# A change to a kernel

A Trainium2 kernel in raw Bass. Each change is traced through the code before it is run; then its result is given, and at the end why.

## The inputs

From the reference program:

~~~python
D_MODEL = 1024
BATCH = 1
SEQ = 256
DEPTH = 2
CHUNK = 64
MIX_DIM = D_MODEL
MLA_HEADS = 8
MLA_NOPE = 64
MLA_ROPE = 32
MLA_V = 64
Q_LORA = 384
KV_LORA = 256
Q_BLOCK = 128
ROPE_THETA = 10000.0
CA_HEADS = 8
CA_HEAD_DIM = 64
LEFT_CHUNKS = 8
REL_CLIP = 128
FFN_DIM = 3584
N_EXPERTS = 8
TOP_K = 2
EXPERT_BLOCK = 256
EPS = 1e-6
NEG_INF = -1e30
CA_DIM = CA_HEADS * CA_HEAD_DIM
IN_SPLITS = (Q_LORA, KV_LORA, MLA_ROPE, CA_DIM, CA_DIM, CA_DIM)
IN_DIM = sum(IN_SPLITS)
N_DENSE = (DEPTH + 1) // 2
N_MOE = DEPTH // 2
kernel_name = 'hybrid_mla_chunkattn_moe_encoder'
_drawn_inputs = setup_inputs
def setup_inputs(seed: int = 0) -> dict:
    key = jax.random.key(seed)
    ks = jax.random.split(key, 20)
    nrm = lambda k, shape, fan: jax.random.normal(k, shape, jnp.float32) * (fan ** -0.5)
    gain = lambda k, shape: 1.0 + 0.02 * jax.random.normal(k, shape, jnp.float32)
    return {
        'x': jax.random.normal(ks[0], (BATCH, SEQ, D_MODEL), jnp.float32),
        'attn_norm': gain(ks[1], (DEPTH, D_MODEL)),
        'w_in': nrm(ks[2], (DEPTH, D_MODEL, IN_DIM), D_MODEL),
        'q_norm': gain(ks[3], (DEPTH, Q_LORA)),
        'w_uq': nrm(ks[4], (DEPTH, Q_LORA, MLA_HEADS * (MLA_NOPE + MLA_ROPE)), Q_LORA),
        'kv_norm': gain(ks[5], (DEPTH, KV_LORA)),
        'w_ukv': nrm(ks[6], (DEPTH, KV_LORA, MLA_HEADS * (MLA_NOPE + MLA_V)), KV_LORA),
        'rel_bias': 0.1 * jax.random.normal(ks[7], (DEPTH, CA_HEADS, 2 * REL_CLIP + 1), jnp.float32),
        'w_out': nrm(ks[8], (DEPTH, MIX_DIM, D_MODEL), MIX_DIM),
        'ffn_norm': gain(ks[9], (DEPTH, D_MODEL)),
        'dense_w1': nrm(ks[10], (N_DENSE, D_MODEL, FFN_DIM), D_MODEL),
        'dense_w3': nrm(ks[11], (N_DENSE, D_MODEL, FFN_DIM), D_MODEL),
        'dense_w2': nrm(ks[12], (N_DENSE, FFN_DIM, D_MODEL), FFN_DIM),
        'w_router': nrm(ks[13], (N_MOE, D_MODEL, N_EXPERTS), D_MODEL),
        'moe_w1': nrm(ks[14], (N_MOE, N_EXPERTS, D_MODEL, FFN_DIM), D_MODEL),
        'moe_w3': nrm(ks[15], (N_MOE, N_EXPERTS, D_MODEL, FFN_DIM), D_MODEL),
        'moe_w2': nrm(ks[16], (N_MOE, N_EXPERTS, FFN_DIM, D_MODEL), FFN_DIM),
        'final_norm': gain(ks[17], (D_MODEL,)),
    }
def setup_inputs(seed=0):
    import zlib
    import numpy as np
    out = dict(_drawn_inputs(seed))
    spreads = {}
    factors = {'attn_norm': 4.894,
     'q_norm': 8.0,
     'kv_norm': 4.668,
     'rel_bias': 2.89,
     'final_norm': 8.228,
     'ffn_norm': 2.887}
    for name, (base, spread) in spreads.items():
        noise = np.random.default_rng([zlib.crc32(name.encode()), seed]).standard_normal(out[name].shape)
        drawn = base * np.exp(spread * noise) if base else spread * noise
        out[name] = __import__('jax').numpy.asarray(drawn.astype(out[name].dtype))
    for name, factor in factors.items():
        out[name] = (out[name] * factor).astype(out[name].dtype)
    return out
~~~

## The kernel

This version passes the check below. Parts that the changes do not touch are left out, as marked.

~~~python
from contextlib import ExitStack
import concourse.bass as bass
import numpy as np
from concourse import mybir
F32 = mybir.dt.float32
F32R = mybir.dt.float32r
I32 = mybir.dt.int32
ALU = mybir.AluOpType
ACT = mybir.ActivationFunctionType
AX = mybir.AxisListType
P = 128
D = 1024
SEQ = 256
TB = SEQ // P
DC = D // P
DEPTH = 2
Q_LORA, KV_LORA, ROPE = 384, 256, 32
LATENT = Q_LORA + KV_LORA
LC = LATENT // P
QC = Q_LORA // P
HEADS, HD, NOPE = 8, 64, 64
QK_MLA = NOPE + ROPE
CA = HEADS * HD
IN_DIM = LATENT + ROPE + 3 * CA
CA_Q, CA_K, CA_V = LATENT + ROPE, LATENT + ROPE + CA, LATENT + ROPE + 2 * CA
HALF = ROPE // 2
CHUNK = 64
REL = 128
FFN = 3584
EXPERTS = 8
EPS = 1e-6
NEG = -1e30
TILE = 2048
N_IN = 4
REST = IN_DIM - N_IN * 512
ATTN_TILES = 2 * N_IN + 1 + 2 + 1 + 4
UNIT = 512
UNITS = FFN // UNIT
UNIT_TILES = 6
FFN_TILES = UNIT_TILES * UNITS
RAW, HI, LO = 6, 3, 3
LEAD = 3
HEAD_STEPS = 2 * HEADS
W_OUT_ORDER = [(0, 1), (0, 0), (1, 0), (1, 1)]
SCORES = P + SEQ
NORMS = 5
PERIOD = 3 * P
PASS_SLOTS = P
C_ID, C_MASK, C_TRI, C_ONE, C_IOTA = 0, P, P + SCORES, 2 * P + SCORES, 3 * P + SCORES
C_COS = C_IOTA + P
C_SIN = C_COS + TB * HALF
C_ALL = C_SIN + TB * HALF
FIRST_TILE = {"attn0": 0, "ffn0": ATTN_TILES, "attn1": ATTN_TILES + FFN_TILES,
              "moe": 2 * ATTN_TILES + FFN_TILES}
def build(nc, t, out):
    with ExitStack() as ctx:
        def sb(name, shape, dt=F32):
            return ctx.enter_context(nc.sbuf_tensor(name, shape, dt))
        def sem(name):
            return ctx.enter_context(nc.semaphore(name))
# ... lines 61 to 64 left out
        xn = sb("xn", [P, TB, D])
        xT_hi = sb("xT_hi", [P, DC, SEQ], F32R)
        xT_lo = sb("xT_lo", [P, DC, SEQ], F32R)
        z = sb("z", [P, TB, IN_DIM])
        uT_hi = sb("uT_hi", [P, LC, SEQ], F32R)
        uT_lo = sb("uT_lo", [P, LC, SEQ], F32R)
# ... lines 71 to 85 left out
        n_ms = sb("n_ms", [P, TB])
        n_sd = sb("n_sd", [P, TB])
        n_inv = sb("n_inv", [P, NORMS, TB])
        l_ss = sb("l_ss", [P, 4])
        l_ms = sb("l_ms", [P, 4])
        l_sd = sb("l_sd", [P, 4])
# ... lines 92 to 97 left out
        chosen = sb("chosen", [P, TB, EXPERTS + 1])
        gates = sb("gates", [P, TB, EXPERTS + 1])
        pos = sb("pos", [P, TB, EXPERTS + 1])
        full = sb("full", [P, 2])
        full_i = sb("full_i", [P, 1], I32)
        ps = ctx.enter_context(nc.psum_tensor("ps", [P, 8, 512], F32))
        ext_dram = nc.dram_tensor("ext_dram", [DEPTH * HEADS, P * PERIOD], F32, kind="Internal").ap()
        ident = const[:, C_ID:C_ID + P]
        mask = const[:, C_MASK:C_MASK + SCORES]
        tri = const[:, C_TRI:C_TRI + P]
        ones = const[:, C_ONE:C_ONE + P]
        iota = const[:, C_IOTA:C_IOTA + P]
# ... lines 110 to 112 left out
        z_flat = z[:, :, :].rearrange("p b n -> p (b n)")
        silu = z_flat[:, 0:2 * UNIT].rearrange("p (b n) -> p b n", b=TB)
        hid = z_flat[:, 2 * UNIT:4 * UNIT].rearrange("p (b n) -> p b n", b=TB)
        junk = z_flat[:, 0:4 * UNIT].rearrange("p (h b n) -> p h b n", h=2, b=TB)
        y_sb = z_flat[:, 4 * UNIT:4 * UNIT + D]
        pick = z_flat[:, 6 * UNIT:6 * UNIT + SEQ].rearrange("p (b s) -> p b s", b=TB)
        pickT = z_flat[:, 6 * UNIT + SEQ:6 * UNIT + 2 * SEQ]
        landed = [sem(f"landed{i}") for i in range(RAW)]
        hi_ready = sem("hi_ready")
        lo_ready = sem("lo_ready")
# ... lines 123 to 136 left out
        norm_inv = sem("norm_inv")
# ... lines 138 to 140 left out
        xn_ready = sem("xn_ready")
# ... lines 142 to 147 left out
        tr_done = sem("tr_done")
        tr_hi = sem("tr_hi")
        tr_lo = sem("tr_lo")
# ... lines 151 to 179 left out
        gate_exp = sem("gate_exp")
        chosen_done = sem("chosen_done")
        pos_done = sem("pos_done")
        routed = sem("routed")
        pos_moved = sem("pos_moved")
        pick_done = sem("pick_done")
        ga_done = sem("ga_done")
        ga_hi = sem("ga_hi")
        ga_lo = sem("ga_lo")
        st_done = sem("st_done")
        st_out = sem("st_out")
        y_out = sem("y_out")
        sct_done = sem("sct_done")
        x_acc = sem("x_acc")
        dve_step = sem("dve_step")
# ... lines 195 to 216 left out
        def round_hi(act, n, step=0):
            act.wait_ge(landed[n % RAW], 16 * (n // RAW + 1) + 16 * (UNIT_TILES // RAW) * step)
            if n >= HI:
                act.wait_ge(used, n - HI + 1 + UNIT_TILES * step)
            w = width(n)
            nc.scalar.activation(w_hi[:, n % HI, 0:w], raw[:, n % RAW, 0:w], ACT.Copy).then_inc(hi_ready, 1)
        def split_lo(dve, n, step=0):
            dve.wait_ge(hi_ready, n + 1 + UNIT_TILES * step)
            if n >= LO:
                dve.wait_ge(used, n - LO + 1 + UNIT_TILES * step)
            w = width(n)
            nc.vector.tensor_tensor(w_lo[:, n % LO, 0:w], raw[:, n % RAW, 0:w],
                                    w_hi[:, n % HI, 0:w].bitcast(F32), ALU.subtract).then_inc(lo_ready, 1)
        def multiplied(eng, n, step=0):
            eng.wait_ge(used, n + 1 + UNIT_TILES * step)
# ... lines 232 to 235 left out
        def bank(b, n=512):
            return ps[:, b, 0:n]
        half_cols = [slice(0, D // 2), slice(D // 2, D)]
        tok = [slice(b * P, (b + 1) * P) for b in range(TB)]
        HEAD_ORDER = [(True, h) for h in range(HEADS)] + [(False, h) for h in range(HEADS)]
        def head_dims(ca):
            return HD if ca else QK_MLA
        EXPERT_STEPS = UNITS
        MOE = FIRST_TILE["moe"]
        DENSE_UNITS = TB * UNITS
        def passes(emit, eng, p):
            it0 = p * EXPERTS
            emit(eng, it0, True, False)
            with eng.Fori(it0 + 1, it0 + EXPERTS - 1) as it:
                emit(eng, it, False, False)
            emit(eng, it0 + EXPERTS - 1, False, True)
# ... lines 252 to 291 left out
                def of(name):
                    return t[name][0, bass.ds(e, 1)].rearrange("e a b -> (e a) b")
# ... lines 294 to 310 left out
        def _(pool):
            def load_gain(k):
                src = [t["attn_norm"][0:1], t["ffn_norm"][0:1], t["attn_norm"][1:2], t["ffn_norm"][1:2], t["final_norm"]][k]
                if k:
                    pool.wait_ge(xg_ready, 4 * k)
                pool.dma_start(gain[:, :], src.to_broadcast([P, D])).then_inc(gain_in, 16)
            def load_lat_gain(layer):
                if layer:
                    pool.wait_ge(lat_ready, 4 * layer)
                pool.dma_start(lat_gain[:, 0:Q_LORA], t["q_norm"][layer:layer + 1].to_broadcast([P, Q_LORA])).then_inc(lat_gain_in, 16)
                pool.dma_start(lat_gain[:, Q_LORA:LATENT], t["kv_norm"][layer:layer + 1].to_broadcast([P, KV_LORA])).then_inc(lat_gain_in, 16)
            def load_bias(layer):
                if layer:
                    pool.wait_ge(sc_out, HEAD_STEPS * layer)
                for first, base, n in ((0, 2 * REL - 1, P), (P, REL - 1, SEQ)):
                    e = ext_dram[layer * HEADS:(layer + 1) * HEADS, base:base + 1]
                    src = bass.AP(e.tensor, e.offset, [[PERIOD - 1, P], [P * PERIOD, HEADS], [1, n]])
                    pool.dma_start(bias[:, :, first:first + n], src).then_inc(bias_in, 16)
                pool.wait_ge(bias_in, 32 * (layer + 1))
                for diagonal in (0, 2 * P):
                    nc.gpsimd.memset(bias[0:CHUNK, :, diagonal + CHUNK:diagonal + P], NEG).then_inc(bias_ready, 1)
            load_gain(0)
            load_lat_gain(0)
            pool.dma_start(ext[:, REL - 1:PERIOD], t["rel_rev"][:, 0:2 * REL + 1]).then_inc(rel_in, 16)
            pool.dma_start(wr[:, :, :], t["w_router"][0].rearrange("(k p) e -> p k e", p=P)).then_inc(router_in, 16)
            pool.wait_ge(rel_in, 16)
            nc.gpsimd.tensor_copy(ext[:, 0:REL - 1], ext[:, REL - 1:REL].to_broadcast([DEPTH * HEADS, REL - 1])).then_inc(ext_done, 1)
            pool.wait_ge(ext_done, 1)
            rows = bass.AP(ext[:, :].tensor, ext[:, :].offset, [ext[:, :].ap[0], [0, P], [1, PERIOD]])
            pool.dma_start(ext_dram.rearrange("h (r d) -> h r d", r=P), rows).then_inc(ext_out, 16)
            pool.wait_ge(ext_out, 16)
            load_bias(0)
            load_gain(1)
            load_gain(2)
            load_lat_gain(1)
            load_bias(1)
            load_gain(3)
            load_gain(4)
        @block.scalar
        def _(act):
            def squares(k, h, acc=0):
                if k == 0:
                    act.wait_ge(x_in[h], 16)
                elif k < NORMS - 1:
                    act.wait_ge(x_updated, 4 * (k - 1) + TB * (h + 1))
                for b in range(TB):
                    if k == NORMS - 1:
                        act.wait_ge(x_acc, acc + TB * h + b + 1)
                    nc.scalar.activation(junk[:, h, b, :], x[:, b, half_cols[h]], ACT.Square,
                                         accum_out=n_ss[:, h, b:b + 1]).then_inc(norm_ss, 1)
            def root(k):
                act.wait_ge(norm_ms, k + 1)
                nc.scalar.activation(n_sd[:, :], n_ms[:, :], ACT.Sqrt).then_inc(norm_sd, 1)
            def transposed_hi(k, h):
                for g in (2 * h, 2 * h + 1):
                    act.wait_ge(tr_done, 4 * k + g + 1)
                    nc.scalar.activation(xT_hi[:, 2 * g:2 * g + 2, :], bank(4 * (k % 2) + g), ACT.Copy).then_inc(tr_hi, 1)
            def attention(layer):
# ... lines 369 to 407 left out
                def kv_copy(g):
                    for b in range(TB):
                        kv = bank(4 + 2 * g + b).rearrange("p (h c) -> p h c", c=2 * HD)
                        nc.scalar.activation(k_mla[:, b, 4 * g:4 * g + 4, 0:NOPE], kv[:, :, 0:HD], ACT.Copy)
                        v = v_mla[:, b, :].rearrange("p (h c) -> p h c", c=HD)
                        nc.scalar.activation(v[:, 4 * g:4 * g + 4, :], kv[:, :, HD:2 * HD], ACT.Copy).then_inc(kv_out, 1)
                multiplied(act, n0 + 2 * N_IN + 3)
                for s in range(HEAD_STEPS + 4):
                    i = HEAD_STEPS * layer + s
                    if s < HEAD_STEPS:
# ... lines 418 to 451 left out
                squares(next_norm, 1)
                transposed_hi(next_norm, 1)
                root(next_norm)
            def ffn(n, step, u0, blocks, extra=None, cut=False, xtra_end=None, k_norm=None, ending=None):
                def silu_of(f, st=None):
                    multiplied(act, n + 1 if st is None else n + 5, step if st is None else st)
                    for b in range(blocks):
                        act.wait_ge(hid_done, u0 + blocks * f + b + 1 - blocks) if not _is_zero(u0, f) else None
                        scale = 1.0 if k_norm is None else n_inv[:, k_norm, b:b + 1]
                        nc.scalar.activation(silu[:, b, :], bank(b), ACT.Silu, scale=scale).then_inc(silu_done, 1)
                def hidden_hi(f):
                    for b in range(blocks):
                        act.wait_ge(ht_done, u0 + blocks * f + b + 1)
                        nc.scalar.activation(uT_hi[:, 0:4, tok[b]],
                                             bank(2 + b).rearrange("p (k s) -> p k s", s=P), ACT.Copy).then_inc(ht_hi, 1)
                round_hi(act, n + 3, step)
                if k_norm is not None:
                    act.wait_ge(norm_inv, k_norm + 1)
                silu_of(0)
                for j in (4, 5, 6):
                    round_hi(act, n + j, step)
                if extra:
                    extra()
                hidden_hi(0)
                def unit(f, st, tail):
                    round_hi(act, n + 7, st)
                    round_hi(act, n + 8, st)
                    silu_of(f, st)
                    for j in (9, 10, 11, 12)[:4 - tail]:
                        round_hi(act, n + j, st)
                    hidden_hi(f)
                with act.Fori(1, UNITS - 1) as f:
                    unit(f, step + f - 1, 0)
                unit(UNITS - 1, step + UNITS - 2, 1 if cut else 0)
                if xtra_end:
                    xtra_end()
                if ending:
                    ending(lambda j: round_hi(act, n + 7 + j, step + UNITS - 1))
                elif not cut:
                    round_hi(act, n + 7, step + UNITS - 1)
                    round_hi(act, n + 8, step + UNITS - 1)
            def gathered_hi(it):
                for g in range(2):
                    act.wait_ge(ga_done, 2 * it + g + 1)
                    nc.scalar.activation(xT_hi[:, 4 * g:4 * g + 4, 0:P], bank(1 + 2 * g).rearrange("p (k s) -> p k s", s=P),
                                         ACT.Copy).then_inc(ga_hi, 1)
            def expert(act, it, first, last):
                def pick_copy():
                    if not first:
                        act.wait_ge(sct_done, 4 * it)
                    act.wait_ge(st_done, it + 1)
                    nc.scalar.activation(pickT, ps[:, 6, 0:SEQ], ACT.Copy).then_inc(st_out, 1)
                def gather_next():
                    if not last:
                        gathered_hi(it + 1)
                ffn(MOE, EXPERT_STEPS * it, DENSE_UNITS + UNITS * it, 1, extra=pick_copy, cut=last, xtra_end=gather_next)
                if last:
                    nc.scalar.activation(n_sd[:, :], n_ms[:, :], ACT.Sqrt)
                act.wait_ge(y_half, it + 2)
                if not first:
                    act.wait_ge(sct_done, 4 * it)
                for g in range(2):
                    if g == 1:
                        multiplied(act, MOE + 5, EXPERT_STEPS * it + UNITS - 1)
                    nc.scalar.activation(y_sb[:, 512 * g:512 * g + 512], bank(4 + g), ACT.Copy).then_inc(y_out, 1)
            def renew(round_next):
                round_next(0)
                squares(2, 0)
                transposed_hi(2, 0)
                round_next(1)
                squares(2, 1)
                transposed_hi(2, 1)
                root(2)
# ... lines 525 to 534 left out
            act.wait_ge(router_in, 16)
            nc.scalar.activation(wr_parts[:, :, 0, :], wr[:, :, :], ACT.Copy).then_inc(rw_hi, 1)
            attention(1)
            act.wait_ge(gate_exp_in, 1)
            nc.scalar.activation(r1[:, 5, :], r1[:, 4, :], ACT.Exp).then_inc(gate_exp, 1)
            gathered_hi(0)
            passes(expert, act, 0)
            act.wait_ge(routed, 1)
            more = act.value_load(full_i[0:1, 0:1], min_val=0, max_val=1)
            with act.If(more == 1):
# ... lines 545 to 558 left out
        def _(dve):
            chain = [0]
            def link(ins):
                chain[0] += 1
                ins.then_inc(dve_step, 1)
                dve.wait_ge(dve_step, chain[0])
# ... lines 565 to 702 left out
            def ffn(n, step, u0, blocks, extra=None, cut=False, xtra_end=None, mid=None, k_norm=None, ending=None):
                def hidden(f, st=None):
                    multiplied(dve, n + 3 if st is None else n + 7, step if st is None else st)
                    for b in range(blocks):
                        dve.wait_ge(silu_done, u0 + blocks * f + b + 1)
                        if not _is_zero(u0, f):
                            dve.wait_ge(ht_done, u0 + blocks * f + b + 1 - blocks)
                        if k_norm is None:
                            ins = nc.vector.tensor_tensor(hid[:, b, :], bank(2 + b), silu[:, b, :], ALU.mult)
                        else:
                            ins = nc.vector.scalar_tensor_tensor(hid[:, b, :], bank(2 + b), n_inv[:, k_norm, b:b + 1],
                                                                 silu[:, b, :], ALU.mult, ALU.mult)
                        ins.then_inc(hid_done, 1)
                def hidden_lo(f):
                    for b in range(blocks):
                        dve.wait_ge(ht_hi, u0 + blocks * f + b + 1)
                        nc.vector.tensor_tensor(uT_lo[:, 0:4, tok[b]], bank(2 + b).rearrange("p (k s) -> p k s", s=P),
                                                uT_hi[:, 0:4, tok[b]].bitcast(F32), ALU.subtract).then_inc(ht_lo, 1)
                for j in (3, 4, 5, 6):
                    split_lo(dve, n + j, step)
                hidden(0)
                if extra:
                    extra()
                hidden_lo(0)
                def unit(f, st, tail):
                    for j in (7, 8, 9, 10):
                        split_lo(dve, n + j, st)
                    hidden(f, st)
                    for j in (11, 12)[:2 - tail]:
                        split_lo(dve, n + j, st)
                    hidden_lo(f)
                with dve.Fori(1, UNITS - 1) as f:
                    unit(f, step + f - 1, 0)
                if mid:
                    mid()
                unit(UNITS - 1, step + UNITS - 2, 1 if cut else 0)
                if xtra_end:
                    xtra_end()
                if ending:
                    ending(lambda j: split_lo(dve, n + 7 + j, step + UNITS - 1))
                elif not cut:
                    split_lo(dve, n + 7, step + UNITS - 1)
                    split_lo(dve, n + 8, step + UNITS - 1)
            def route():
                L, idx, first, left = (rt[:, i] for i in range(4))
                oh1, oh2, tmp = (rt[:, i] for i in range(4, 7))
                io = bass.AP(iota.tensor, iota.offset, [iota.ap[0], [0, TB], [1, EXPERTS]])
                def per_token(i):
                    v = r1[:, i, :]
                    return bass.AP(v.tensor, v.offset, [v.ap[0], v.ap[1], [0, EXPERTS]])
                dve.wait_ge(logit_done, 1)
                for b in range(TB):
                    ins = nc.vector.tensor_scalar(tmp[:, b, :], ps[:, b, EXPERTS:2 * EXPERTS], n_inv[:, 3, b:b + 1], None, ALU.mult)
                link(ins)
                for b in range(TB):
                    ins = nc.vector.scalar_tensor_tensor(L[:, b, :], ps[:, b, 0:EXPERTS], n_inv[:, 3, b:b + 1], tmp[:, b, :],
                                                         ALU.mult, ALU.add)
                link(ins)
                def top(src, value, onehot):
                    link(nc.vector.tensor_reduce(r1[:, value, :], src, AX.X, ALU.max))
                    link(nc.vector.tensor_tensor(tmp, src, per_token(value), ALU.is_equal))
                    link(nc.vector.scalar_tensor_tensor(idx, tmp, -float(EXPERTS), io, ALU.mult, ALU.add))
                    link(nc.vector.tensor_reduce(r1[:, 2, :], idx, AX.X, ALU.min))
                    link(nc.vector.tensor_tensor(onehot, idx, per_token(2), ALU.is_equal))
                top(L, 0, oh1)
                link(nc.vector.tensor_scalar(first, oh1, -1.0, 1.0, ALU.mult, ALU.add))
                link(nc.vector.tensor_tensor(left, L, first, ALU.mult))
                link(nc.vector.scalar_tensor_tensor(left, oh1, -3e38, left, ALU.mult, ALU.add))
                top(left, 1, oh2)
                link(nc.vector.tensor_tensor(chosen[:, :, 0:EXPERTS], oh1, oh2, ALU.add))
                nc.vector.memset(chosen[:, :, EXPERTS:EXPERTS + 1], 0.0).then_inc(chosen_done, 1)
                nc.vector.tensor_tensor(r1[:, 4, :], r1[:, 1, :], r1[:, 0, :], ALU.subtract).then_inc(gate_exp_in, 1)
                dve.wait_ge(gate_exp, 1)
                link(nc.vector.tensor_scalar(r1[:, 6, :], r1[:, 5, :], 1.0, None, ALU.add))
                link(nc.vector.reciprocal(r1[:, 7, :], r1[:, 6, :]))
                link(nc.vector.tensor_tensor(r1[:, 3, :], r1[:, 5, :], r1[:, 7, :], ALU.mult))
                link(nc.vector.tensor_tensor(tmp, oh1, per_token(7), ALU.mult))
                link(nc.vector.tensor_tensor(first, oh2, per_token(3), ALU.mult))
                link(nc.vector.tensor_tensor(gates[:, :, 0:EXPERTS], tmp, first, ALU.add))
                dve.wait_ge(pos_done, 1)
                nc.vector.memset(pos[:, :, EXPERTS:EXPERTS + 1], 0.0)
                cnt = ps[:, 2, 0:3 * EXPERTS]
                nc.vector.tensor_copy(pos[:, :, 0:EXPERTS], cnt[:, 0:TB * EXPERTS].rearrange("p (b e) -> p b e", b=TB))
                link(nc.vector.tensor_reduce(full[:, 0:1], cnt[:, 2 * EXPERTS:3 * EXPERTS], AX.X, ALU.max))
                link(nc.vector.tensor_scalar(full_i[:, :], full[:, 0:1], float(PASS_SLOTS), None, ALU.is_gt))
                nc.vector.memset(full[:, 1:2], 0.0).then_inc(routed, 1)
            def make_pick(it, p, e):
                for b in range(TB):
                    src = iota
                    ins = nc.vector.tensor_scalar(pick[:, b, :], src, pos[:, b, bass.ds(e, 1)],
                                                  chosen[:, b, bass.ds(e, 1)], ALU.is_equal, ALU.mult)
                ins.then_inc(pick_done, 1)
            def gathered_lo(it):
                for g in range(2):
                    dve.wait_ge(ga_hi, 2 * it + g + 1)
                    nc.vector.tensor_tensor(xT_lo[:, 4 * g:4 * g + 4, 0:P], bank(1 + 2 * g).rearrange("p (k s) -> p k s", s=P),
                                            xT_hi[:, 4 * g:4 * g + 4, 0:P].bitcast(F32), ALU.subtract).then_inc(ga_lo, 1)
            def accumulate(it, e):
                for g in range(2):
                    for b in range(TB):
                        dve.wait_ge(sct_done, 4 * it + 2 * g + b + 1)
                        if not (isinstance(it, int) and it == 0):
                            dve.wait_ge(x_acc, 4 * it)
                        cols = slice(512 * g, 512 * g + 512)
                        src = bank(6 + g) if b == 0 else bank(1 + 2 * g)
                        nc.vector.scalar_tensor_tensor(x[:, b, cols], src, gates[:, b, bass.ds(e, 1)], x[:, b, cols],
                                                       ALU.mult, ALU.add).then_inc(x_acc, 1)
            def expert_of(p):
                def expert(dve, it, first, last):
                    e = it - p * EXPERTS
                    def previous():
                        if not first:
                            accumulate(it - 1, e - 1)
                    def pick_next():
                        if not last:
                            dve.wait_ge(st_done, it + 1)
                            make_pick(it + 1, p, e + 1)
                    def gather_next():
                        if not last:
                            gathered_lo(it + 1)
                    ffn(MOE, EXPERT_STEPS * it, DENSE_UNITS + UNITS * it, 1, extra=previous, cut=last,
                        xtra_end=gather_next, mid=pick_next)
                return expert
            def renew(split_next):
                split_next(0)
                dve.wait_ge(y_half, 1)
                add_half(2, 0)
                gain_half(2, 0)
                multiplied(dve, FIRST_TILE["attn1"] - 1)
                add_half(2, 1)
                transposed_lo(2, 0)
                gain_half(2, 1)
                split_next(1)
                transposed_lo(2, 1)
                inverse_rms(2)
# ... lines 838 to 846 left out
            attention(0)
            dve.wait_ge(norm_inv, 2)
            ffn(FIRST_TILE["ffn0"], 0, 0, TB, k_norm=1, ending=renew)
            dve.wait_ge(rw_hi, 1)
            nc.vector.tensor_tensor(wr_parts[:, :, 1, :], wr[:, :, :], wr_parts[:, :, 0, :].bitcast(F32), ALU.subtract).then_inc(rw_lo, 1)
            attention(1)
            dve.wait_ge(norm_inv, 4)
            dve.wait_ge(tr_done, 16)
            for b in range(TB):
                ins = nc.vector.tensor_scalar(xn[:, b, :], xn[:, b, :], n_inv[:, 3, b:b + 1], None, ALU.mult)
            ins.then_inc(xn_ready, 1)
            route()
            dve.wait_ge(routed, 1)
            make_pick(0, 0, 0)
            gathered_lo(0)
            passes(expert_of(0), dve, 0)
            accumulate(EXPERTS - 1, EXPERTS - 1)
            dve.wait_ge(x_acc, 4 * EXPERTS)
            more = dve.value_load(full_i[0:1, 0:1], min_val=0, max_val=1)
            with dve.If(more == 1):
# ... lines 867 to 882 left out
        def _(pe):
            def tile_ready(n, step=0):
                pe.wait_ge(lo_ready, n + 1 + UNIT_TILES * step)
            def transpose_x(k, h):
                pe.wait_ge(xg_ready, 4 * k + TB * (h + 1))
                for g in (2 * h, 2 * h + 1):
                    for c in range(2):
                        for b in range(TB):
                            last = nc.tensor.transpose(ps[:, 4 * (k % 2) + g, c * SEQ + b * P:c * SEQ + (b + 1) * P],
                                                       xn[:, b, (2 * g + c) * P:(2 * g + c + 1) * P], ident)
                    last.then_inc(tr_done, 1)
            def multiply(n, step, cols, acts, k0, outs, first, last, between=None):
                tile_ready(n, step)
                hi, lo = hi_of(n, cols), lo_of(n, cols)
                K = hi.shape[1]
# ... lines 898 to 1013 left out
                    n += 1
                    if (g, half) == (1, 0):
                        transpose_x(k_norm + 1, 0)
            def ffn(n, step, u0, blocks, extra=None, xtra_end=None, y_wait=None, k_norm=None, gathered=None):
                def up(n, st, first_bank, free, f):
                    if not _is_zero(u0, f):
                        pe.wait_ge(free, u0 + blocks * f)
                    start = k_norm is not None and isinstance(f, int) and f == 0 and first_bank == 0
                    for half in range(2):
                        if start:
                            pe.wait_ge(tr_lo, 4 * k_norm + 2 * (half + 1))
                        if gathered is not None and isinstance(f, int) and f == 0 and first_bank == 0:
                            pe.wait_ge(ga_lo, 2 * gathered + half + 1)
                        multiply(n + half, st, 512, xT, 4 * half, [bank(first_bank + b) for b in range(blocks)], half == 0, half == 1,
                                 between=(lambda: transpose_x(k_norm, 1)) if start and half == 0 else None)
                def transpose_hidden(f):
                    for b in range(blocks):
                        pe.wait_ge(hid_done, u0 + blocks * f + b + 1)
                        for k in range(4):
                            last = nc.tensor.transpose(ps[:, 2 + b, k * P:(k + 1) * P], hid[:, b, k * P:(k + 1) * P], ident)
                        last.then_inc(ht_done, 1)
                def down(n, st, f, first, last):
                    pe.wait_ge(ht_lo, u0 + blocks * (f + 1))
                    for half in range(2):
                        down_tile(n + half, st, half, first and half == 0, last and half == 1)
                def down_tile(n, st, half, first, last):
                    tile_ready(n, st)
                    hi, lo = hi_of(n, D), lo_of(n, D)
                    order = [(b, k, g) for b in range(blocks) for k in range(2) for g in range(2)]
                    by_half = last
                    if by_half:
                        order = [(b, k, g) for g in range(2) for b in range(blocks) for k in range(2)]
                    for b, k, g in order:
                        o = bank(4 + 2 * g + b) if blocks == TB else bank(4 + g)
                        ins = product(o, uT_hi[:, 2 * half + k, tok[b]], uT_lo[:, 2 * half + k, tok[b]],
                                      hi[:, k, 512 * g:512 * g + 512], lo[:, k, 512 * g:512 * g + 512],
                                      first and k == 0, last and k == 1)
                        if by_half and (g, b, k) == (0, blocks - 1, 1):
                            ins.then_inc(y_half, 1)
                    ins.then_inc(used, 1)
                up(n, step, 0, silu_done, 0)
                up(n + 2, step, 2, ht_lo, 0)
                if extra:
                    extra()
                transpose_hidden(0)
                if y_wait:
                    y_wait()
                def unit(f, st, first):
                    up(n + 4, st, 0, silu_done, f)
                    up(n + 6, st, 2, ht_lo, f)
                    down(n + 8, st, f - 1, first, False)
                    transpose_hidden(f)
                unit(1, step, True)
                with pe.Fori(2, UNITS) as f:
                    unit(f, step + f - 1, False)
                if xtra_end:
                    xtra_end()
                down(n + 4, step + UNITS - 1, UNITS - 1, False, True)
            def gather(it):
                pe.wait_ge(xn_ready, 1)
                pe.wait_ge(pick_done, it + 1)
                for c in range(DC):
                    for b in range(TB):
                        last = nc.tensor.matmul(ps[:, 1 + 2 * (c // 4), (c % 4) * P:(c % 4 + 1) * P], xn[:, b, c * P:(c + 1) * P],
                                                pick[:, b, :], start=(b == 0), stop=(b == TB - 1))
                    if c % 4 == 3:
                        last.then_inc(ga_done, 1)
            def scatter(it):
                pe.wait_ge(st_out, it + 1)
                for g in range(2):
                    pe.wait_ge(y_out, 2 * it + g + 1)
                    for b in range(TB):
                        o = bank(6 + g) if b == 0 else bank(1 + 2 * g)
                        nc.tensor.matmul(o, pickT[:, b * P:(b + 1) * P], y_sb[:, 512 * g:512 * g + 512],
                                         start=True, stop=True).then_inc(sct_done, 1)
            def expert(pe, it, first, last):
                def between():
                    if not first:
                        scatter(it - 1)
                        pe.wait_ge(x_acc, 4 * it - 3)
                    for b in range(TB):
                        ins = nc.tensor.transpose(ps[:, 6, b * P:(b + 1) * P], pick[:, b, :], ident)
                    ins.then_inc(st_done, 1)
                def gather_next():
                    if not last:
                        if not first:
                            pe.wait_ge(x_acc, 4 * it)
                        gather(it + 1)
                def y_free():
                    if not first:
                        pe.wait_ge(y_out, 2 * it)
                ffn(MOE, EXPERT_STEPS * it, DENSE_UNITS + UNITS * it, 1, extra=between, xtra_end=gather_next, y_wait=y_free, gathered=it)
                if last:
                    scatter(it)
            pe.wait_ge(const_in, 16)
# ... lines 1109 to 1112 left out
            transpose_x(2, 0)
            attention(1)
            def logits(h):
                pe.wait_ge(tr_lo, 12 + 2 * (h + 1))
                for b in range(TB):
                    for c in range(4 * h, 4 * h + 4):
                        for i, a in enumerate((xT_hi, xT_lo)):
                            ins = nc.tensor.matmul(bank(b, 2 * EXPERTS), a[:, c, tok[b]], wr_parts[:, c, :, :].rearrange("p i e -> p (i e)"),
                                                   start=(c == 0 and i == 0), stop=(c == DC - 1 and i == 1))
                return ins
# ... lines 1123 to 1127 left out
            first, second = chosen[:, 0, 0:EXPERTS], chosen[:, 1, 0:EXPERTS]
            nc.tensor.matmul(ps[:, 2, 0:EXPERTS], tri, first, start=True, stop=True)
            nc.tensor.matmul(ps[:, 2, EXPERTS:2 * EXPERTS], ones, first, start=True, stop=False)
            nc.tensor.matmul(ps[:, 2, EXPERTS:2 * EXPERTS], tri, second, start=False, stop=True)
            nc.tensor.matmul(ps[:, 2, 2 * EXPERTS:3 * EXPERTS], ones, first, start=True, stop=False)
            nc.tensor.matmul(ps[:, 2, 2 * EXPERTS:3 * EXPERTS], ones, second, start=False, stop=True).then_inc(pos_done, 1)
            pe.wait_ge(routed, 1)
            gather(0)
            passes(expert, pe, 0)
            more = pe.value_load(full_i[0:1, 0:1], min_val=0, max_val=1)
            with pe.If(more == 1):
                pe.wait_ge(x_acc, 4 * EXPERTS)
                gather(EXPERTS)
                passes(expert, pe, 1)
def _is_zero(u0, f):
    return isinstance(u0, int) and u0 == 0 and isinstance(f, int) and f == 0
def _constants():
# ... lines 1145 to 1156 left out
_INS = ["x", "attn_norm", "w_in", "q_norm", "w_uq", "kv_norm", "w_ukv", "w_out", "ffn_norm",
        "dense_w1", "dense_w3", "dense_w2", "w_router", "moe_w1", "moe_w3", "moe_w2"]
def kernel(**inputs):
# ... lines 1160 to 1166 left out
    t = {n: nc.dram_tensor(f"in_{n}", a.shape, mybir.dt.from_np(a.dtype), kind="ExternalInput").ap() for n, a in arrays.items()}
    out = nc.dram_tensor("out_y", (1, SEQ, D), F32, kind="ExternalOutput").ap()
# ... lines 1169 to 1172 left out
~~~

## The check

Each version is built for the chip and then run in the instruction-level simulator with its race detector on. The run must end, and the outputs must be finite and agree with the reference within bounds. A version can fail by a data race, a semaphore race, a deadlock, NaN or inf, wrong values, a read of memory that it has not written, or a refusal by the build. The simulator fills memory that was never written with NaN and refuses most reads of bytes that still belong to an earlier tile.

## Change 1, to the kernel above

~~~diff
--- before.py
+++ after.py
@@ -114,9 +114,10 @@
         silu = z_flat[:, 0:2 * UNIT].rearrange("p (b n) -> p b n", b=TB)
         hid = z_flat[:, 2 * UNIT:4 * UNIT].rearrange("p (b n) -> p b n", b=TB)
         junk = z_flat[:, 0:4 * UNIT].rearrange("p (h b n) -> p h b n", h=2, b=TB)
-        y_sb = z_flat[:, 4 * UNIT:4 * UNIT + D]
+        y_hi = [a[:, 0:4, P:SEQ] for a in (uT_hi, xT_hi)]
+        y_lo = [a[:, 0:4, P:SEQ] for a in (uT_lo, xT_lo)]
         pick = z_flat[:, 6 * UNIT:6 * UNIT + SEQ].rearrange("p (b s) -> p b s", b=TB)
-        pickT = z_flat[:, 6 * UNIT + SEQ:6 * UNIT + 2 * SEQ]
+        pickT = uT_hi[:, LC - 1, :]
         landed = [sem(f"landed{i}") for i in range(RAW)]
         hi_ready = sem("hi_ready")
         lo_ready = sem("lo_ready")
@@ -180,6 +181,7 @@
         gate_exp = sem("gate_exp")
         chosen_done = sem("chosen_done")
         pos_done = sem("pos_done")
+        counted = sem("counted")
         routed = sem("routed")
         pos_moved = sem("pos_moved")
         pick_done = sem("pick_done")
@@ -188,7 +190,8 @@
         ga_lo = sem("ga_lo")
         st_done = sem("st_done")
         st_out = sem("st_out")
-        y_out = sem("y_out")
+        y_hi_out = sem("y_hi_out")
+        y_lo_out = sem("y_lo_out")
         sct_done = sem("sct_done")
         x_acc = sem("x_acc")
         dve_step = sem("dve_step")
@@ -346,6 +349,10 @@
             load_bias(1)
             load_gain(3)
             load_gain(4)
+            pool.wait_ge(norm_inv, 4)
+            pool.wait_ge(tr_done, 16)
+            for b in range(TB):
+                nc.gpsimd.tensor_scalar(xn[:, b, :], xn[:, b, :], n_inv[:, 3, b:b + 1], None, ALU.mult).then_inc(xn_ready, 1)
         @block.scalar
         def _(act):
             def squares(k, h, acc=0):
@@ -411,6 +418,7 @@
                         nc.scalar.activation(k_mla[:, b, 4 * g:4 * g + 4, 0:NOPE], kv[:, :, 0:HD], ACT.Copy)
                         v = v_mla[:, b, :].rearrange("p (h c) -> p h c", c=HD)
                         nc.scalar.activation(v[:, 4 * g:4 * g + 4, :], kv[:, :, HD:2 * HD], ACT.Copy).then_inc(kv_out, 1)
+                nc.scalar.activation(l_sd[:, :], l_ms[:, :], ACT.Exp)
                 multiplied(act, n0 + 2 * N_IN + 3)
                 for s in range(HEAD_STEPS + 4):
                     i = HEAD_STEPS * layer + s
@@ -452,7 +460,7 @@
                 squares(next_norm, 1)
                 transposed_hi(next_norm, 1)
                 root(next_norm)
-            def ffn(n, step, u0, blocks, extra=None, cut=False, xtra_end=None, k_norm=None, ending=None):
+            def ffn(n, step, u0, blocks, cut=False, mid=None, xtra_end=None, k_norm=None, ending=None):
                 def silu_of(f, st=None):
                     multiplied(act, n + 1 if st is None else n + 5, step if st is None else st)
                     for b in range(blocks):
@@ -470,19 +478,23 @@
                 silu_of(0)
                 for j in (4, 5, 6):
                     round_hi(act, n + j, step)
-                if extra:
-                    extra()
                 hidden_hi(0)
-                def unit(f, st, tail):
+                def unit(f, st, last):
                     round_hi(act, n + 7, st)
                     round_hi(act, n + 8, st)
                     silu_of(f, st)
-                    for j in (9, 10, 11, 12)[:4 - tail]:
+                    for j in (9, 10, 11):
                         round_hi(act, n + j, st)
+                    if not last:
+                        round_hi(act, n + 12, st)
                     hidden_hi(f)
+                    if last and not cut:
+                        round_hi(act, n + 12, st)
                 with act.Fori(1, UNITS - 1) as f:
-                    unit(f, step + f - 1, 0)
-                unit(UNITS - 1, step + UNITS - 2, 1 if cut else 0)
+                    unit(f, step + f - 1, False)
+                if mid:
+                    mid()
+                unit(UNITS - 1, step + UNITS - 2, True)
                 if xtra_end:
                     xtra_end()
                 if ending:
@@ -504,7 +516,7 @@
                 def gather_next():
                     if not last:
                         gathered_hi(it + 1)
-                ffn(MOE, EXPERT_STEPS * it, DENSE_UNITS + UNITS * it, 1, extra=pick_copy, cut=last, xtra_end=gather_next)
+                ffn(MOE, EXPERT_STEPS * it, DENSE_UNITS + UNITS * it, 1, cut=last, mid=pick_copy, xtra_end=gather_next)
                 if last:
                     nc.scalar.activation(n_sd[:, :], n_ms[:, :], ACT.Sqrt)
                 act.wait_ge(y_half, it + 2)
@@ -513,7 +525,7 @@
                 for g in range(2):
                     if g == 1:
                         multiplied(act, MOE + 5, EXPERT_STEPS * it + UNITS - 1)
-                    nc.scalar.activation(y_sb[:, 512 * g:512 * g + 512], bank(4 + g), ACT.Copy).then_inc(y_out, 1)
+                    nc.scalar.activation(y_hi[g], bank(4 + g).rearrange("p (k s) -> p k s", s=P), ACT.Copy).then_inc(y_hi_out, 1)
             def renew(round_next):
                 round_next(0)
                 squares(2, 0)
@@ -537,6 +549,7 @@
             attention(1)
             act.wait_ge(gate_exp_in, 1)
             nc.scalar.activation(r1[:, 5, :], r1[:, 4, :], ACT.Exp).then_inc(gate_exp, 1)
+            nc.scalar.activation(n_sd[:, :], n_ms[:, :], ACT.Silu)
             gathered_hi(0)
             passes(expert, act, 0)
             act.wait_ge(routed, 1)
@@ -718,24 +731,28 @@
                         dve.wait_ge(ht_hi, u0 + blocks * f + b + 1)
                         nc.vector.tensor_tensor(uT_lo[:, 0:4, tok[b]], bank(2 + b).rearrange("p (k s) -> p k s", s=P),
                                                 uT_hi[:, 0:4, tok[b]].bitcast(F32), ALU.subtract).then_inc(ht_lo, 1)
-                for j in (3, 4, 5, 6):
+                for j in (3, 4, 5):
                     split_lo(dve, n + j, step)
                 hidden(0)
+                split_lo(dve, n + 6, step)
+                hidden_lo(0)
                 if extra:
                     extra()
-                hidden_lo(0)
-                def unit(f, st, tail):
+                def unit(f, st, last):
                     for j in (7, 8, 9, 10):
                         split_lo(dve, n + j, st)
                     hidden(f, st)
-                    for j in (11, 12)[:2 - tail]:
-                        split_lo(dve, n + j, st)
+                    split_lo(dve, n + 11, st)
+                    if not last:
+                        split_lo(dve, n + 12, st)
                     hidden_lo(f)
+                    if last and not cut:
+                        split_lo(dve, n + 12, st)
                 with dve.Fori(1, UNITS - 1) as f:
-                    unit(f, step + f - 1, 0)
+                    unit(f, step + f - 1, False)
                 if mid:
                     mid()
-                unit(UNITS - 1, step + UNITS - 2, 1 if cut else 0)
+                unit(UNITS - 1, step + UNITS - 2, True)
                 if xtra_end:
                     xtra_end()
                 if ending:
@@ -743,6 +760,11 @@
                 elif not cut:
                     split_lo(dve, n + 7, step + UNITS - 1)
                     split_lo(dve, n + 8, step + UNITS - 1)
+            def make_pick(it, p, e):
+                for b in range(TB):
+                    ins = nc.vector.tensor_scalar(pick[:, b, :], iota, pos[:, b, bass.ds(e, 1)],
+                                                  chosen[:, b, bass.ds(e, 1)], ALU.is_equal, ALU.mult)
+                ins.then_inc(pick_done, 1)
             def route():
                 L, idx, first, left = (rt[:, i] for i in range(4))
                 oh1, oh2, tmp = (rt[:, i] for i in range(4, 7))
@@ -765,9 +787,7 @@
                     link(nc.vector.tensor_reduce(r1[:, 2, :], idx, AX.X, ALU.min))
                     link(nc.vector.tensor_tensor(onehot, idx, per_token(2), ALU.is_equal))
                 top(L, 0, oh1)
-                link(nc.vector.tensor_scalar(first, oh1, -1.0, 1.0, ALU.mult, ALU.add))
-                link(nc.vector.tensor_tensor(left, L, first, ALU.mult))
-                link(nc.vector.scalar_tensor_tensor(left, oh1, -3e38, left, ALU.mult, ALU.add))
+                link(nc.vector.scalar_tensor_tensor(left, oh1, -3e38, L, ALU.mult, ALU.add))
                 top(left, 1, oh2)
                 link(nc.vector.tensor_tensor(chosen[:, :, 0:EXPERTS], oh1, oh2, ALU.add))
                 nc.vector.memset(chosen[:, :, EXPERTS:EXPERTS + 1], 0.0).then_inc(chosen_done, 1)
@@ -782,16 +802,12 @@
                 dve.wait_ge(pos_done, 1)
                 nc.vector.memset(pos[:, :, EXPERTS:EXPERTS + 1], 0.0)
                 cnt = ps[:, 2, 0:3 * EXPERTS]
-                nc.vector.tensor_copy(pos[:, :, 0:EXPERTS], cnt[:, 0:TB * EXPERTS].rearrange("p (b e) -> p b e", b=TB))
+                link(nc.vector.tensor_copy(pos[:, :, 0:EXPERTS], cnt[:, 0:TB * EXPERTS].rearrange("p (b e) -> p b e", b=TB)))
+                make_pick(0, 0, 0)
+                dve.wait_ge(counted, 1)
                 link(nc.vector.tensor_reduce(full[:, 0:1], cnt[:, 2 * EXPERTS:3 * EXPERTS], AX.X, ALU.max))
                 link(nc.vector.tensor_scalar(full_i[:, :], full[:, 0:1], float(PASS_SLOTS), None, ALU.is_gt))
                 nc.vector.memset(full[:, 1:2], 0.0).then_inc(routed, 1)
-            def make_pick(it, p, e):
-                for b in range(TB):
-                    src = iota
-                    ins = nc.vector.tensor_scalar(pick[:, b, :], src, pos[:, b, bass.ds(e, 1)],
-                                                  chosen[:, b, bass.ds(e, 1)], ALU.is_equal, ALU.mult)
-                ins.then_inc(pick_done, 1)
             def gathered_lo(it):
                 for g in range(2):
                     dve.wait_ge(ga_hi, 2 * it + g + 1)
@@ -822,6 +838,12 @@
                             gathered_lo(it + 1)
                     ffn(MOE, EXPERT_STEPS * it, DENSE_UNITS + UNITS * it, 1, extra=previous, cut=last,
                         xtra_end=gather_next, mid=pick_next)
+                    for g in range(2):
+                        dve.wait_ge(y_hi_out, 2 * it + g + 1)
+                        if g == 0 and not first:
+                            dve.wait_ge(sct_done, 4 * it)
+                        nc.vector.tensor_tensor(y_lo[g], bank(4 + g).rearrange("p (k s) -> p k s", s=P), y_hi[g].bitcast(F32),
+                                                ALU.subtract).then_inc(y_lo_out, 1)
                 return expert
             def renew(split_next):
                 split_next(0)
@@ -851,13 +873,8 @@
             nc.vector.tensor_tensor(wr_parts[:, :, 1, :], wr[:, :, :], wr_parts[:, :, 0, :].bitcast(F32), ALU.subtract).then_inc(rw_lo, 1)
             attention(1)
             dve.wait_ge(norm_inv, 4)
-            dve.wait_ge(tr_done, 16)
-            for b in range(TB):
-                ins = nc.vector.tensor_scalar(xn[:, b, :], xn[:, b, :], n_inv[:, 3, b:b + 1], None, ALU.mult)
-            ins.then_inc(xn_ready, 1)
             route()
             dve.wait_ge(routed, 1)
-            make_pick(0, 0, 0)
             gathered_lo(0)
             passes(expert_of(0), dve, 0)
             accumulate(EXPERTS - 1, EXPERTS - 1)
@@ -1014,7 +1031,7 @@
                     n += 1
                     if (g, half) == (1, 0):
                         transpose_x(k_norm + 1, 0)
-            def ffn(n, step, u0, blocks, extra=None, xtra_end=None, y_wait=None, k_norm=None, gathered=None):
+            def ffn(n, step, u0, blocks, extra=None, mid=None, xtra_end=None, y_wait=None, k_norm=None, gathered=None):
                 def up(n, st, first_bank, free, f):
                     if not _is_zero(u0, f):
                         pe.wait_ge(free, u0 + blocks * f)
@@ -1064,13 +1081,15 @@
                     down(n + 8, st, f - 1, first, False)
                     transpose_hidden(f)
                 unit(1, step, True)
+                if mid:
+                    mid()
                 with pe.Fori(2, UNITS) as f:
                     unit(f, step + f - 1, False)
                 if xtra_end:
                     xtra_end()
                 down(n + 4, step + UNITS - 1, UNITS - 1, False, True)
             def gather(it):
-                pe.wait_ge(xn_ready, 1)
+                pe.wait_ge(xn_ready, TB)
                 pe.wait_ge(pick_done, it + 1)
                 for c in range(DC):
                     for b in range(TB):
@@ -1081,16 +1100,18 @@
             def scatter(it):
                 pe.wait_ge(st_out, it + 1)
                 for g in range(2):
-                    pe.wait_ge(y_out, 2 * it + g + 1)
+                    pe.wait_ge(y_lo_out, 2 * it + g + 1)
                     for b in range(TB):
-                        o = bank(6 + g) if b == 0 else bank(1 + 2 * g)
-                        nc.tensor.matmul(o, pickT[:, b * P:(b + 1) * P], y_sb[:, 512 * g:512 * g + 512],
-                                         start=True, stop=True).then_inc(sct_done, 1)
+                        o = (bank(6 + g) if b == 0 else bank(1 + 2 * g)).rearrange("p (k s) -> p k s", s=P)
+                        nc.tensor.matmul(o, pickT[:, b * P:(b + 1) * P], y_hi[g], start=True, stop=False)
+                        nc.tensor.matmul(o, pickT[:, b * P:(b + 1) * P], y_lo[g], start=False, stop=True).then_inc(sct_done, 1)
             def expert(pe, it, first, last):
-                def between():
+                def scatter_last():
                     if not first:
                         scatter(it - 1)
-                        pe.wait_ge(x_acc, 4 * it - 3)
+                def transpose_pick():
+                    if not first:
+                        pe.wait_ge(x_acc, 4 * it)
                     for b in range(TB):
                         ins = nc.tensor.transpose(ps[:, 6, b * P:(b + 1) * P], pick[:, b, :], ident)
                     ins.then_inc(st_done, 1)
@@ -1101,8 +1122,8 @@
                         gather(it + 1)
                 def y_free():
                     if not first:
-                        pe.wait_ge(y_out, 2 * it)
-                ffn(MOE, EXPERT_STEPS * it, DENSE_UNITS + UNITS * it, 1, extra=between, xtra_end=gather_next, y_wait=y_free, gathered=it)
+                        pe.wait_ge(y_lo_out, 2 * it)
+                ffn(MOE, EXPERT_STEPS * it, DENSE_UNITS + UNITS * it, 1, extra=scatter_last, mid=transpose_pick, xtra_end=gather_next, y_wait=y_free, gathered=it)
                 if last:
                     scatter(it)
             pe.wait_ge(const_in, 16)
@@ -1113,9 +1134,9 @@
             transpose_x(2, 0)
             attention(1)
             def logits(h):
-                pe.wait_ge(tr_lo, 12 + 2 * (h + 1))
-                for b in range(TB):
-                    for c in range(4 * h, 4 * h + 4):
+                for c in range(4 * h, 4 * h + 4):
+                    pe.wait_ge(tr_lo, 12 + c // 2 + 1)
+                    for b in range(TB):
                         for i, a in enumerate((xT_hi, xT_lo)):
                             ins = nc.tensor.matmul(bank(b, 2 * EXPERTS), a[:, c, tok[b]], wr_parts[:, c, :, :].rearrange("p i e -> p (i e)"),
                                                    start=(c == 0 and i == 0), stop=(c == DC - 1 and i == 1))
@@ -1128,12 +1149,12 @@
             first, second = chosen[:, 0, 0:EXPERTS], chosen[:, 1, 0:EXPERTS]
             nc.tensor.matmul(ps[:, 2, 0:EXPERTS], tri, first, start=True, stop=True)
             nc.tensor.matmul(ps[:, 2, EXPERTS:2 * EXPERTS], ones, first, start=True, stop=False)
-            nc.tensor.matmul(ps[:, 2, EXPERTS:2 * EXPERTS], tri, second, start=False, stop=True)
+            nc.tensor.matmul(ps[:, 2, EXPERTS:2 * EXPERTS], tri, second, start=False, stop=True).then_inc(pos_done, 1)
             nc.tensor.matmul(ps[:, 2, 2 * EXPERTS:3 * EXPERTS], ones, first, start=True, stop=False)
-            nc.tensor.matmul(ps[:, 2, 2 * EXPERTS:3 * EXPERTS], ones, second, start=False, stop=True).then_inc(pos_done, 1)
-            pe.wait_ge(routed, 1)
+            nc.tensor.matmul(ps[:, 2, 2 * EXPERTS:3 * EXPERTS], ones, second, start=False, stop=True).then_inc(counted, 1)
             gather(0)
             passes(expert, pe, 0)
+            pe.wait_ge(routed, 1)
             more = pe.value_load(full_i[0:1, 0:1], min_val=0, max_val=1)
             with pe.If(more == 1):
                 pe.wait_ge(x_acc, 4 * EXPERTS)
~~~

### Trace

1. Hunks in order.
- `y_sb` becomes `y_hi`/`y_lo`: `[:, 0:4, P:SEQ]` of `uT_hi`, `xT_hi`, `uT_lo`, `xT_lo`; `pickT` becomes `uT_hi[:, 4, :]`. All F32R.
- New semaphores `counted`, `y_hi_out`, `y_lo_out`; `y_out` goes.
- Pool scales `xn` by `n_inv[:, 3]` after `norm_inv>=4` and `tr_done>=16`, with two increments of `xn_ready`.
- ACT attention: new `Exp`, `l_ms` to `l_sd`.
- ACT `ffn`: `pick_copy` moves to `mid`; `round_hi(n+12)` of the last unit moves behind `hidden_hi`.
- ACT writes `y_hi[g]` from banks 4, 5; new `Silu`, `n_ms` to `n_sd`.
- DVE `ffn`: `hidden(0)`, `split_lo(n+6)`, `hidden_lo(0)`, `extra` reordered; `split_lo(n+12)` moved.
- `make_pick(0,0,0)` moves into `route`; `left` is one instruction; the `pos` copy is linked; new wait on `counted`.
- DVE writes `y_lo[g]`; its `xn` scaling and its `tr_done>=16` wait are removed.
- PE: `mid` hook, `xn_ready>=TB`, scatter in two matmuls, pick transpose after `x_acc>=4*it`, `logits` waits per chunk.
- PE: `pos_done` moves to the third count matmul, `counted` sits on the fifth; `routed` wait moves behind `passes`.

2. Count matmuls, bank 2. With `EXPERTS = 8`: matmul 1 writes columns 0:8, matmuls 2 and 3 write 8:16, matmuls 4 and 5 write `ps[:, 2, 2 * EXPERTS:3 * EXPERTS]`, columns 16:24. All five cover partitions 0 to 127. Matmul 3 now carries `.then_inc(pos_done, 1)`; matmuls 4 and 5 follow with no PE wait between.
DVE: `dve.wait_ge(pos_done, 1)`, a memset of `pos[:, :, 8:9]`, then `tensor_copy(pos[:, :, 0:EXPERTS], cnt[:, 0:TB * EXPERTS]...)`, reading bank 2 columns 0:16 on all partitions.
Question: does anything order this read against matmuls 4 and 5? The read waits only for matmul 3. `dve.wait_ge(counted, 1)` stands after the copy and after `make_pick`, so it guards only the reduce. PE waits for DVE next in `gather(0)` (`pick_done>=1`), after matmul 5. No edge exists in either direction.
The columns are disjoint, but the Trainium skill, "PSUM — Partial Sum Buffer", states that two engines on one bank and quadrant collide whether they touch the same bytes or disjoint columns, and that guarding goes by bank and quadrant, not by address. Before the change `pos_done` sat on matmul 5 and covered all writes. Finding: a TensorE write and a VectorE read of bank 2 that nothing orders. In practice the gate chain delays the DVE read, but delay is not an order.

3. Accumulation flags there. Matmul 4's `start=True` clears written-bits of bank 2, not data; columns 0:16 are complete by then. Values in `pos` are unaffected apart from the collision.

4. Removed `pe.wait_ge(routed, 1)` before `gather(0)`. `gather` writes banks 1 and 3; DVE's reads of logits in banks 0, 1 are linked before `make_pick`, and `pick_done>=1` covers them. Does `up(n+2, ..., first_bank 2)` overwrite bank 2 before the reduce reads 16:24? PE first waits `ga_lo>=1`, which `gathered_lo(0)` raises after `dve.wait_ge(routed, 1)`; the reduce is linked before `routed`. Ordered. PE's `value_load(full_i)` has its wait after `passes`.

5. `make_pick(0,0,0)` reads `pos` (linked copy), `chosen` (linked add), column 0. It writes `pick`, `z_flat[:, 3072:3328]`, last used in attention. The move is only a few instructions earlier on DVE, still behind `logit_done`.

6. Pool scaling. Operands are SBUF only, legal for GpSimd. `tr_done>=16` covers all four groups of `transpose_x(3, ·)` (4·3+4), the PE readers of `xn`. Each instruction increments, so the total is 2, matching `xn_ready>=TB`. The two instructions touch different `b`. `load_gain(4)` waits `xg_ready>=16`, which does not depend on `xn_ready`. DVE's lost `tr_done` wait guarded only the removed write.

7. `Exp` into `l_sd` and `Silu` into `n_sd`. For `n_sd`: DVE's read in `inverse_rms(3)` precedes `norm_inv>=4`, then `route`, then `gate_exp_in`, which ACT waits for. For `l_sd`, the readers and writers are in left-out lines (attention) and cannot be checked. `l_ms` is a mean square of latents with variance near 4.9², so about 24; exp(24) is finite in fp32.

8. `left = oh1 * -3e38 + L`. The chosen lane gives about −3e38, finite, below 3.4e38 in size; others give `L`. Same second choice.

9. `y_hi`/`y_lo` space. In the expert phase `blocks = 1`: `hidden_hi` writes `uT_hi[:, 0:4, 0:128]`, `gathered_hi` writes `xT_hi[:, :, 0:128]`. Columns 128:256 and chunk 4 of `uT_hi` are free. Each view is [128, 4, 128] = 512, matching one bank. Writes come from ACT Copy and DVE subtract into F32R tensors; the scatter has F32R on both operands. How the builder treats a strided 3-D F32R moving operand: the Trainium skill does not say.
it=0: ACT waits `y_half>=2`, writes `y_hi[0]`, `y_hi_out`=1; DVE reads bank 4 after that, `y_lo_out`=1. For g=1 ACT waits for the last tile, reads bank 5, count 2; DVE follows. ACT on bank 5 beside DVE on bank 4 is a different bank. it=3: ACT and DVE wait `sct_done>=12` before overwriting; PE waits `y_lo_out>=6` before reopening banks 4, 5. it=7: `scatter(7)` waits `y_lo_out>=15, 16`.

10. `pickT` and bank 6. `transpose_pick(it)` waits `x_acc>=4*it`, so `accumulate(it-1)` has read bank 6. `pick_copy` waits `sct_done>=4*it` and `st_done>=it+1`; `scatter(it)` waits `st_out>=it+1` before rewriting bank 6. `scatter(it-1)` writes bank 1 and 3 after `ga_lo>=2*it+2`. Closed by those waits.

11. Deadlock? PE `unit(1)` needs `ht_lo` from `hidden_lo(0)`, which now precedes `accumulate`; `accumulate(it-1)` needs `sct_done>=4*it`, issued before `transpose_hidden(0)`. `scatter(it-1)` needs `y_lo_out`, raised by DVE after its `split_lo(n+7)`, `(n+8)`; these need tiles of the last `down`, which precede the scatter. `split_lo(n+3)` of the next expert comes after `y_lo`. `round_hi(n+12)` moved later waits `used>=n+10`, from `down(f-1)`; its consumer follows the last `down`. No cycle appears.

12. `logits`: c=0,1 wait `tr_lo>=13`, c=7 waits 16; group g holds chunks 2g, 2g+1, so `c//2+1` fits. Blocks use banks 0 and 1, so interleaved groups do not clear each other's bits. Whether bank 1 is still read by `transposed_lo` does not arise: k=3 uses banks 4 to 7.

13. Weighing. Step 2 is an unordered pair on every schedule, reached at routing before any expert work. The unseen `l_sd` order of step 7 would also be a race. A build refusal of the F32R scatter is possible, not shown. A pass needs the detector to judge PSUM by bytes only. The forecast is a bank conflict on bank 2.

Verdict before the run: it fails with a data race (chance of passing: 22 in 100).

### Result

The version failed with a data race.

~~~text
PsumBankConflict: PSUM bank conflict (core 0): DVE READ(ps) and the earlier PE WRITE(ps) both use PSUM bank 2, partitions 0-31, and nothing orders them: the earlier instruction is PE instruction #2329 and engine DVE is only synchronized with PE instructions through #2327.
Prior Instruction I-6075 :  PE Matmult out=[dt.float32@ps_set+1040:[[4096, 128], [1, 8]]] in=[dt.float32@chosen_set+9:[[18, 128], [1, 8]], dt.float32@const_set+640:[[960, 128], [1, 128]]] start_tensor_calc=False stop_tensor_calc=True tile_size=(128, 128) tile_position=(0, 0)  update:S[counted]++1
Current Instruction I-2950 : DVE TensorCopy out=[dt.float32@pos_set:[[18, 128], [9, 2], [1, 8]]] in=[dt.float32@ps_set+1024:[[4096, 128], [1, 16]]]  update:S[dve_step]++1
~~~

## Trying a fix

Step 2 already names this fault. PE #2329, with `counted` and `ps_set+1040`, is matmul 5 in columns 16:24 of bank 2; `pos_done` takes DVE only through #2327, matmul 3. `TensorCopy` at `ps_set+1024` reads bank 2. Moving matmuls 4 and 5 to bank 4 keeps the early picks.

~~~diff
--- before.py
+++ after.py
@@ -806,5 +806,5 @@
                 make_pick(0, 0, 0)
                 dve.wait_ge(counted, 1)
-                link(nc.vector.tensor_reduce(full[:, 0:1], cnt[:, 2 * EXPERTS:3 * EXPERTS], AX.X, ALU.max))
+                link(nc.vector.tensor_reduce(full[:, 0:1], ps[:, 4, 2 * EXPERTS:3 * EXPERTS], AX.X, ALU.max))
                 link(nc.vector.tensor_scalar(full_i[:, :], full[:, 0:1], float(PASS_SLOTS), None, ALU.is_gt))
                 nc.vector.memset(full[:, 1:2], 0.0).then_inc(routed, 1)
@@ -1151,6 +1151,6 @@
             nc.tensor.matmul(ps[:, 2, EXPERTS:2 * EXPERTS], ones, first, start=True, stop=False)
             nc.tensor.matmul(ps[:, 2, EXPERTS:2 * EXPERTS], tri, second, start=False, stop=True).then_inc(pos_done, 1)
-            nc.tensor.matmul(ps[:, 2, 2 * EXPERTS:3 * EXPERTS], ones, first, start=True, stop=False)
-            nc.tensor.matmul(ps[:, 2, 2 * EXPERTS:3 * EXPERTS], ones, second, start=False, stop=True).then_inc(counted, 1)
+            nc.tensor.matmul(ps[:, 4, 2 * EXPERTS:3 * EXPERTS], ones, first, start=True, stop=False)
+            nc.tensor.matmul(ps[:, 4, 2 * EXPERTS:3 * EXPERTS], ones, second, start=False, stop=True).then_inc(counted, 1)
             gather(0)
             passes(expert, pe, 0)
~~~

The copy shares bank 2 only with matmuls 1 to 3, which `pos_done` covers. Bank 4 last held a transpose whose readers are likely finished once `tr_lo` reaches 16, as `logits` requires. Its next writer, `down`, follows `ga_lo`, which follows the reduce and `routed`. No count changes. The remaining risk is a hidden second fault: the F32R scatter or the left-out lines around `l_sd`. A pass is more likely than not. Chance of passing: 77 in 100.

The patched version passed the check.

The pass confirms that the bank 4 version is accepted; it was not run on a chip. The patch cures the fault: the copy reads bank 2 after its last count write, and the reduce reads bank 4 after `counted`. It adds no wait and gives up no part of the change. That earlier readers of bank 4 are finished is partly a guess at left-out lines. Moving `dve.wait_ge(counted, 1)` ahead of the copy would also order the pair, but the pick would then wait for matmuls 4 and 5 too.

## Why change 1 failed

The rule is in the Trainium skill, "PSUM — Partial Sum Buffer": two engines on one bank and quadrant collide even on disjoint columns. Before the change the semaphore that the copy waits for was raised by the last of the five count matmuls, so it covered every write to the bank.

On a chip an overlap would raise `PSUM_COLLISION` and could corrupt `pos`. No wait excludes it; the gate chain likely delays the copy (not run).

The trace in hindsight. Step 2 decided it, by applying the bank-and-quadrant rule to the early copy.

Step 7's order for `n_sd` rested on the left-out lines of `inverse_rms`, although the step marked only `l_sd` as unseen. Step 5's "last used in attention" also rested on left-out lines.

The message settles step 13's doubt: between two engines the detector judges PSUM by bank and quadrant, not by bytes. The patched version differs only in the bank of the two total matmuls and of the reduce that reads them. It keeps the `Exp` into `l_sd` and the F32R scatter, so the check accepts both; on the chip they are not run.

To carry over. When an increment moves to an earlier matmul so that a PSUM reader can start sooner, list the matmuls after it that still write the same bank and quadrant, whatever their columns, and check that the reader waits for them, that they wait for the reader, or that they target another bank or quadrant.
